# A change to a kernel

A Trainium2 kernel in raw Bass. Each change is traced through the code before it is run; then its result is given, and at the end why.

## The inputs

From the reference program:

~~~python
D_MODEL = 1024
BATCH = 1
SEQ = 512
DEPTH = 2
GRID_W = 64
CTX_LEN = 256
EPS = 1e-6
ADA_SCALE = 0.5
HEAD_DIM = 128
BLOCK = 128
A_Q_HEADS = 8
A_KV_HEADS = 2
A_REP = A_Q_HEADS // A_KV_HEADS
WINDOW = 128
B_Q_HEADS = 8
B_KV_HEADS = 2
B_REP = B_Q_HEADS // B_KV_HEADS
ROPE_THETA = 10000.0
A_Q = A_Q_HEADS * HEAD_DIM
A_KV = A_KV_HEADS * HEAD_DIM
B_Q = B_Q_HEADS * HEAD_DIM
B_KV = B_KV_HEADS * HEAD_DIM
ATTN_SPLITS = [A_Q, A_KV, A_KV, A_Q, B_Q, B_KV, B_KV, B_Q]
ATTN_IN = sum(ATTN_SPLITS)
ATTN_WIDTH = A_Q + B_Q
D_INNER = 2 * D_MODEL
SSM_HEAD_DIM = 64
SSM_HEADS = D_INNER // SSM_HEAD_DIM
SSM_GROUPS = 8
D_STATE = 128
D_CONV = 3
SSM_CHUNK = 128
CONV_DIM = D_INNER + 2 * SSM_GROUPS * D_STATE
SSM_SPLITS = [D_INNER, CONV_DIM, 2 * SSM_HEADS]
SSM_IN = sum(SSM_SPLITS)
kernel_name = "hybrid_ctx_prefix_attn_ssd_backbone"
_drawn_inputs = setup_inputs
def setup_inputs(seed: int = 0) -> dict:
    key = jax.random.key(seed)
    ks = jax.random.split(key, 24)
    na = (DEPTH + 1) // 2
    ns = DEPTH // 2
    nrm = lambda k, shape, scale: jax.random.normal(k, shape, jnp.float32) * scale
    dt0 = jnp.exp(jax.random.uniform(ks[16], (ns, 2, SSM_HEADS), jnp.float32, math.log(1e-3), math.log(1e-1)))
    return {
        "x": nrm(ks[0], (BATCH, SEQ, D_MODEL), 1.0),
        "c": nrm(ks[1], (BATCH, D_MODEL), 1.0),
        "ctx": nrm(ks[2], (BATCH, CTX_LEN, D_MODEL), 1.0),
        "c_ctx": nrm(ks[3], (D_MODEL,), 1.0),
        "w_ada": nrm(ks[4], (DEPTH, D_MODEL, 3 * D_MODEL), ADA_SCALE * D_MODEL ** -0.5),
        "b_ada": nrm(ks[5], (DEPTH, 3 * D_MODEL), 0.01),
        "norm_pre": 1.0 + nrm(ks[6], (DEPTH, D_MODEL), 0.05),
        "norm_post": 1.0 + nrm(ks[7], (DEPTH, D_MODEL), 0.05),
        "attn_w_in": nrm(ks[8], (na, D_MODEL, ATTN_IN), D_MODEL ** -0.5),
        "attn_w_out": nrm(ks[9], (na, ATTN_WIDTH, D_MODEL), ATTN_WIDTH ** -0.5),
        "attn_sink": nrm(ks[10], (na, A_Q_HEADS), 0.5),
        "attn_q_norm": 1.0 + nrm(ks[11], (na, HEAD_DIM), 0.05),
        "attn_k_norm": 1.0 + nrm(ks[12], (na, HEAD_DIM), 0.05),
        "ssm_w_in": nrm(ks[13], (ns, D_MODEL, SSM_IN), D_MODEL ** -0.5),
        "ssm_conv_w": nrm(ks[14], (ns, D_CONV, CONV_DIM), D_CONV ** -0.5),
        "ssm_conv_b": nrm(ks[15], (ns, CONV_DIM), 0.01),
        "ssm_dt_bias": dt0 + jnp.log(-jnp.expm1(-dt0)),
        "ssm_a_log": jnp.log(jax.random.uniform(ks[17], (ns, 2, SSM_HEADS), jnp.float32, 1.0, 16.0)),
        "ssm_d": 1.0 + nrm(ks[18], (ns, SSM_HEADS), 0.1),
        "ssm_norm": 1.0 + nrm(ks[19], (ns, D_INNER), 0.05),
        "ssm_w_out": nrm(ks[20], (ns, D_INNER, D_MODEL), D_INNER ** -0.5),
    }
def setup_inputs(seed=0):
    import zlib
    import numpy as np
    out = dict(_drawn_inputs(seed))
    spreads = {}
    factors = {'b_ada': 2.812,
     'norm_post': 2.793,
     'attn_sink': 8.0,
     'attn_q_norm': 8.0,
     'attn_k_norm': 8.0,
     'ssm_conv_b': 8.0,
     'ssm_d': 4.044,
     'ssm_norm': 4.054}
    for name, (base, spread) in spreads.items():
        noise = np.random.default_rng([zlib.crc32(name.encode()), seed]).standard_normal(out[name].shape)
        drawn = base * np.exp(spread * noise) if base else spread * noise
        out[name] = __import__('jax').numpy.asarray(drawn.astype(out[name].dtype))
    for name, factor in factors.items():
        out[name] = (out[name] * factor).astype(out[name].dtype)
    return out
~~~

## The kernel

This version passes the check below. Parts that the changes do not touch are left out, as marked.

~~~python
import concourse.bass as bass
from concourse import mybir
from contextlib import ExitStack
P = 128
D_MODEL, SEQ, CTX = 1024, 512, 256
TOK = CTX + SEQ
TT = TOK // P
CT = CTX // P
KT = D_MODEL // P
EPS = 1e-6
HEADS = 16
GROUPS = 4
SCALE = P ** -0.5
NR = 4
# ... lines 15 to 17 left out
SSM_GROUPS = 8
SSM_HEADS = 32
GH = SSM_HEADS // SSM_GROUPS
HD = 64
GW = GH * HD
LT = SEQ // P
DIRS = 2
# ... lines 25 to 32 left out
R_LOG, R_EA, R_WE, R_DEC, R_D = 0, 4, 8, 13, 18
TAB_ROWS = 19
STEPS = 5
# ... lines 36 to 38 left out
def build(nc, io):
    f32, f32r = mybir.dt.float32, mybir.dt.float32r
    ALU, ACT, AX = mybir.AluOpType, mybir.ActivationFunctionType, mybir.AxisListType
    PE_, V_, A_, G_ = nc.tensor, nc.vector, nc.scalar, nc.gpsimd
    ds = bass.ds
    keep = ExitStack()
    def sbuf(stack, name, shape, dt=f32):
        return stack.enter_context(nc.sbuf_tensor(name, shape, dt))
    def psum(name, shape):
        return keep.enter_context(nc.psum_tensor(name, shape, f32))
    def sem(name):
        return keep.enter_context(nc.semaphore(name))
    def f(ap):
        return ap.bitcast(f32)
    wraw = sbuf(keep, "wraw", [P, NR, KT, P])
    whi = sbuf(keep, "whi", [P, 2, KT, P], f32r)
# ... lines 55 to 135 left out
    for name, n in (("U", 3 * TOK + SEQ), ("sz", LT * GW), ("E", DIRS * GH * P), ("y1", 2 * GW), ("y2", GW),
                    ("y3", GW), ("yg", GW)):
        places[name] = x1flat[:, at:at + n]
        at += n
    U, sz, E, y1, y2, y3, yg = places.values()
    U = [U[:, i * TOK:min((i + 1) * TOK, 3 * TOK + SEQ)] for i in range(4)]
    with ExitStack() as s:
        rows1 = sbuf(s, "rows1", [P, NROWS - 8])
        TAB = sbuf(s, "TAB", [P, TAB_ROWS, 2 * SSM_HEADS])
        GP = sbuf(s, "GP", [P, TAB_ROWS, DIRS, GH])
        acu = sbuf(s, "acu", [P, TT, 2 * SSM_HEADS])
        ahi = sbuf(s, "ahi", [P, TT, 2 * SSM_HEADS], f32r)
        alo = sbuf(s, "alo", [P, TT, 2 * SSM_HEADS], f32r)
        aghi = sbuf(s, "aghi", [P, LT, DIRS, GH], f32r)
        aglo = sbuf(s, "aglo", [P, LT, DIRS, GH], f32r)
        trir = sbuf(s, "trir", [P, DIRS, P], f32r)
        onesr = sbuf(s, "onesr", [P, P], f32r)
        negr = sbuf(s, "negr", [P, DIRS, P], f32r)
        convh = sbuf(s, "convh", [P, 4 * 32])
        normh = sbuf(s, "normh", [P, 16])
        gtap = sbuf(s, "gtap", [P, 4, 4])
        gnorm = sbuf(s, "gnorm", [P, 2])
        xt = sbuf(s, "xt", [P, TT, GW])
        xthi = sbuf(s, "xthi", [P, LT, GW], f32r)
        xtlo = sbuf(s, "xtlo", [P, LT, GW], f32r)
        bthi = sbuf(s, "bthi", [P, TT, P], f32r)
        btlo = sbuf(s, "btlo", [P, TT, P], f32r)
        bfhi = sbuf(s, "bfhi", [P, 2, SEQ], f32r)
        bflo = sbuf(s, "bflo", [P, 2, SEQ], f32r)
        xw = sbuf(s, "xw", [P, 2, DIRS * GW])
        xwhi = sbuf(s, "xwhi", [P, 2, DIRS * GW], f32r)
        xwlo = sbuf(s, "xwlo", [P, 2, DIRS * GW], f32r)
        hcur = sbuf(s, "hcur", [P, DIRS * GW])
        hdec = sbuf(s, "hdec", [P, DIRS * GW])
        Hhi = sbuf(s, "Hhi", [P, LT, DIRS, GW], f32r)
        Hlo = sbuf(s, "Hlo", [P, LT, DIRS, GW], f32r)
        Wm = sbuf(s, "Wm", [P, GH * P])
# ... lines 173 to 179 stand in the diff
        ynm = sbuf(s, "ynm", [P, GW])
        yvv = sbuf(s, "yvv", [P, 2])
        yrs = sbuf(s, "yrs", [P, 2])
        YT = sbuf(s, "YT", [P, 2, SEQ])
    ph.close()
    ph = ExitStack()
    X2 = sbuf(ph, "X2", [P, TT, D_MODEL])
    with ExitStack() as s:
        Y1hi = sbuf(s, "Y1hi", [P, HEADS, SEQ], f32r)
        Y1lo = sbuf(s, "Y1lo", [P, HEADS, SEQ], f32r)
        Y1raw = sbuf(s, "Y1raw", [P, 2, SEQ])
        Yo1 = sbuf(s, "Yo1", [P, LT, D_MODEL])
        grow1 = sbuf(s, "grow1", [P, D_MODEL])
        junk3 = sbuf(s, "junk3", [P, 512])
        dg1 = sbuf(s, "dg1", [P, KT, P])
    s_small = sem("small_loaded")
    s_x = [sem(f"x_loaded{t}") for t in range(TT)]
    s_w = [sem(f"raw_weights_loaded{i}") for i in range(NR)]
    s_const = sem("constants_made")
    s_whi, s_wlo, s_wused = sem("weight_hi"), sem("weight_lo"), sem("weight_used")
    s_ada = sem("modulation_tile_done")
    s_c = sem("silu_c_step")
    s_mod = sem("modulation_columns")
    s_gain = sem("gain_columns")
    s_ssq, s_var, s_rstd = sem("sum_of_squares"), sem("variance"), sem("rstd")
    s_xn = sem("x_normed")
    s_xt, s_hs, s_hh, s_hl = sem("x_transposed"), sem("h_scaled"), sem("h_hi"), sem("h_lo")
    s_qc, s_ql, s_gc, s_gl = sem("q_ctx_proj"), sem("q_lat_proj"), sem("g_ctx_proj"), sem("g_lat_proj")
    s_rope = sem("rope_step")
    s_qhi, s_qlo = sem("q_hi"), sem("q_lo")
# ... lines 210 to 240 left out
    W_SSM = W_DT + 1
    W_OUT1 = W_SSM + 4 + 6 * SSM_GROUPS - 4
    USES_SSM = [n + 2 * KT // NR for n in USES_OUT0]
    TRI_STEPS = 11
    Q_OUT1 = W_OUT1 - W_SSM
    USES_OUT1 = [n + Q_OUT1 // 3 for n in USES_SSM[:3]] + [USES_SSM[3] + 1]
# ... lines 247 to 263 left out
    s_st, s_hd, s_hc, s_Hh, s_Hl = (sem("state_added"), sem("state_decayed"), sem("state_new"), sem("state_hi"),
                                    sem("state_lo"))
    s_r, s_e, s_ed, s_wm, s_m, s_mh, s_ml = (sem("log_decays"), sem("decays"), sem("decays_dt"), sem("decays_summed"),
                                             sem("cb_decayed"), sem("cb_decayed_hi"), sem("cb_decayed_lo"))
    s_yd, s_y1, s_y2, s_y3, s_yy = sem("y_chunk"), sem("y_off_scaled"), sem("y_diag_d"), sem("y_off_sum"), sem("y_sum")
    s_xD, s_yg, s_yq, s_yv, s_yr, s_yn = (sem("x_d"), sem("y_gated1"), sem("y_squares"), sem("y_variance"),
# ... lines 270 to 280 left out
    ybank = (psS[:, 0:512], psS[:, 512:1024])
# ... lines 282 to 289 left out
    def _(sp):
# ... lines 291 to 293 left out
        for t in range(NR):
            sp.dma_start(wraw[:, t], io["w_ada"][0, t]).then_inc(s_w[t], 16)
        for t in range(TT):
            sp.dma_start(X0[:, t, :], io["xc"][t]).then_inc(s_x[t], 16)
        for t in range(NR, ADA_EARLY):
            sp.wait_ge(s_ada, 2 * (t - NR + 1))
            sp.dma_start(wraw[:, t % NR], io["w_ada"][0, t]).then_inc(s_w[t % NR], 16)
# ... lines 301 to 304 left out
        def w_in_load(u):
            sp.dma_start(wraw[:, u % 2], io["w_in"][u]).then_inc(s_w[u % 2], 16)
        def late_load(n):
            sp.wait_ge(s_ada, 2 * (ADA_EARLY - 2 + n + 1))
            sp.dma_start(wraw[:, 2 + n % 2], io["w_ada_late"][n]).then_inc(s_w[2 + n % 2], 16)
# ... lines 310 to 327 left out
        def head_loads(j):
            for c in range(2):
                sp.wait_ge(s_wlo, W_HEAD0 + 2 * (j - 1) + c + 1)
                sp.dma_start(wraw[:, c], io["w_in"][NW_KV + 2 * j + c]).then_inc(s_w[c], 16)
# ... lines 332 to 336 left out
        for c in (2, 3):
            if c == 2:
                sp.wait_ge(s_ada, 4 * ADA)
            sp.dma_start(wraw[:, c], io["w_out0"][c]).then_inc(s_w[c], 16)
# ... lines 341 to 344 left out
        for c in range(2):
            sp.wait_ge(s_wlo, W_OUT0 - 2 + c + 1)
            sp.dma_start(wraw[:, c], io["w_out0"][c]).then_inc(s_w[c], 16)
# ... lines 348 to 353 left out
        for c in range(NR, 2 * KT):
            sp.wait_ge(s_wlo, W_OUT0 + c - NR + 1)
            sp.dma_start(wraw[:, c % NR], io["w_out0"][c]).then_inc(s_w[c % NR], 16)
        sp.wait_ge(s_wlo, W_OUT0 + 2 * KT)
        sp.dma_start(wraw[:, NR - 1, :, 0:2 * SSM_HEADS], io["w_dt"]).then_inc(s_w[NR - 1], 16)
        def tile_load(q, q3):
            sp.wait_ge(s_wlo, W_SSM + q - 2 if not (isinstance(q, int) and q < 3) else W_OUT0 + 2 * KT - 3 + q)
            sp.dma_start(wraw[:, q3], io["w_ssm"][q]).then_inc(s_w[q3], 16)
# ... lines 362 to 364 left out
        for t in range(LT):
            sp.dma_start(io["x1_spill"][t], X1[:, CT + t, :]).then_inc(s_x1s, 16)
# ... lines 367 to 383 left out
        def out1_load(c):
            if c < NR - 1:
                sp.wait_ge(s_wlo, W_OUT1 - 2 + c)
            elif c == NR - 1:
                sp.wait_ge(s_wlo, W_DT + 1)
            else:
                sp.wait_ge(s_wlo, W_OUT1 + c - NR + 1)
            sp.dma_start(wraw[:, c % NR], io["w_out1"][c]).then_inc(s_w[c % NR], 16)
# ... lines 392 to 403 left out
    def window(b, banded):
        if b < CT:
            lo = hi = 0
        elif banded:
            lo, hi = max(0, b - CT - 1), min(LT, b - CT + 2)
# ... lines 409 to 436 left out
    def _(act):
        def weight_hi(tile, par, slot, use):
            w = 2 * tile + par
            act.wait_ge(s_w[slot], 16 * use)
            free_hi_lo(act, w, par, tile)
            A_.activation(whi[:, par], wraw[:, slot], ACT.Copy).then_inc(s_whi, 1)
# ... lines 443 to 450 left out
        for t in range(TT):
            A_.activation(X0[:, t, :], X0[:, t, :], ACT.Copy, scale=rstd[:, 0, t:t + 1]).then_inc(s_xn, 1)
# ... lines 453 to 474 left out
        def q_hi(e, par):
            act.wait_ge(s_rope, e + 1)
            A_.activation(Qhi[:, par, :], QR[:], ACT.Copy).then_inc(s_qhi, 1)
# ... lines 478 to 486 left out
        for g in range(GROUPS):
# ... lines 488 to 495 left out
            A_.activation(TH[:, 0:CTX], psC[:, 0:CTX], ACT.Copy).then_inc(s_thc, 1)
            act.wait_ge(s_gl, g + 1)
            A_.activation(TH[:, CTX:TOK], psL[1][:, :], ACT.Copy).then_inc(s_thl, 1)
            weight_hi(g + 1, 1, 1, USES_ADA + g + 2)
            act.wait_ge(s_vt, g + 1)
            A_.activation(Vhi[:, :, g * P:(g + 1) * P], psT[:, 0:TOK].rearrange("p (t d) -> p t d", t=TT),
                          ACT.Copy).then_inc(s_vhi, 1)
# ... lines 503 to 506 left out
            A_.activation(Khi[:, g, :], QR[:], ACT.Copy).then_inc(s_qhi, 1)
# ... lines 508 to 514 left out
        def attention(r, last):
            for s in range(SLOTS + 3):
# ... lines 517 to 532 left out
                if 1 <= s <= SLOTS:
# ... lines 534 to 538 left out
                    A_.activation(PThi[:, a // P:TT, (pb % 2) * P:(pb % 2 + 1) * P],
                                  psT[:, a:TOK].rearrange("p (t q) -> p t q", q=P), ACT.Copy).then_inc(s_pth, 1)
# ... lines 541 to 564 left out
        for nh in range(2):
            for c in range(KT):
# ... lines 567 to 569 left out
                if nh == 0:
                    for k in (2 * c, 2 * c + 1):
                        act.wait_ge(s_yld[k % 2], 16 * (k // 2 + 1))
                        A_.activation(Yhi[:, k, :], Yraw[:, k % 2, :], ACT.Copy).then_inc(s_yh, 1)
                        if 1 <= k < HEADS - 1:
                            y_load(k + 1)
                if nh == 0 and c in (5, 7):
                    v = (c - 5) // 2
                    act.wait_ge(s_gr4, KT * (v + 1))
                    A_.activation(grow[:, v, :], psT[:, :], ACT.Copy).then_inc(s_gre, 1)
# ... lines 580 to 591 left out
        for t in range(TT):
            A_.activation(XN[:, t, :], X1[:, t, :], ACT.Copy, scale=rstd[:, 2, t:t + 1]).then_inc(s_xn, 1)
# ... lines 594 to 603 left out
        def ssm_hi(q, q3, q2):
            act.wait_ge(s_w[q3], 16 * (USES_SSM[q3] + 1) + 16 * q)
            A_.activation(whi[:, q2], wraw[:, q3], ACT.Copy).then_inc(s_whi, 1)
        act.wait_ge(s_w[NR - 1], 16 * (USES_SSM[NR - 1] + 1))
        out_chunk_done(act, 2 * KT - 2)
        A_.activation(whi[:, 0, :, 0:H2_], wraw[:, NR - 1, :, 0:H2_], ACT.Copy).then_inc(s_whi, 1)
        out_chunk_done(act, 2 * KT - 1)
        ssm_hi(0, 0, 1)
# ... lines 612 to 618 left out
        A_.activation(ahi[:], dt_a, ACT.Copy).then_inc(s_aa, 1)
# ... lines 620 to 623 left out
        A_.activation(acu[:], cF, ACT.Copy)
        A_.activation(TAB[:, R_EA:R_EA + LT, :], cF[:, CT:TT, :], ACT.Exp)
        for i in range(STEPS):
# ... lines 627 to 647 left out
        ssm_hi(0, 1, 0)
        for i in range(4):
# ... lines 650 to 652 left out
            if i < 2:
                ssm_hi(0 if i == 0 else 1, (2 + i) % 3, (1 + i) % 2)
            elif i == 2:
                ssm_hi(1, 1, 1)
            else:
                ssm_hi(1, 2, 0)
            conv_tanh(0, i, first=i == 0)
        def squares(g, c):
            act.wait_ge(s_yg, LT * g + c + 1)
            A_.activation(y1[:, 0:GW], yg, ACT.Square, accum_out=yss[:, 0:1]).then_inc(s_yq, 1)
        def y_norm(g, c):
            act.wait_ge(s_yr, LT * g + c + 1)
            A_.activation(ynm[:], yg, ACT.Copy, scale=yrs[:, 0:1]).then_inc(s_yn, 1)
        def y_out(g, c):
# ... lines 667 to 670 left out
            for i in range(2):
                last = A_.activation(YT[:, i, c * P:(c + 1) * P], psV[:, i * P:(i + 1) * P], ACT.Copy,
                                     scale=gnorm[:, i:i + 1])
            last.then_inc(s_yte, 1)
        def decays(g, c):
# ... lines 676 to 678 left out
            for d in range(DIRS):
                for h in range(GH):
                    x = slice((d * GH + h) * P, (d * GH + h + 1) * P)
                    last = A_.activation(E[:, x], psT[:, x], ACT.Exp, bias=GP[:, R_LOG + c, d, h:h + 1])
            last.then_inc(s_e, 1)
        def weighted_hi(g, i):
            act.wait_ge(s_xw, STEPS * g + i + 1)
            A_.activation(xwhi[:, i % 2], xw[:, i % 2], ACT.Copy).then_inc(s_xwh, 1)
        def cb_hi(g, c):
            act.wait_ge(s_m, LT * g + c + 1)
            if c:
                act.wait_ge(s_yd, LT * g + c)
            A_.activation(Mhi[:], Mf[:], ACT.Copy).then_inc(s_mh, 1)
        def ssd(g, last):
            G = g + 1
            ps = psT[:, 0:TOK].rearrange("p (t d) -> p t d", t=TT)
            for i in range(3):
                act.wait_ge(s_tx, 3 * g + i + 1)
                A_.activation(xt[:, :, i * P:(i + 1) * P] if i < 2 else bthi[:], ps, ACT.Copy).then_inc(s_txe, 1)
            act.wait_ge(s_txe, 3 * g + 2)
            A_.activation(xthi[:], xt[:, CT:TT, :], ACT.Copy).then_inc(s_txh, 1)
            weighted_hi(g, 0)
            weighted_hi(g, 1)
            act.wait_ge(s_zc, 2 * g + 1)
            if not last:
                ssm_hi(2 * g + 2, 0, 1)
            act.wait_ge(s_u, 4 * g + 4)
            A_.activation(bfhi[:, 0, :], U[2][:, CTX:TOK], ACT.Copy)
            A_.activation(bfhi[:, 1, :], U[3], ACT.Copy).then_inc(s_bfh, 1)
            act.wait_ge(s_zc, 2 * g + 2)
# ... lines 709 to 720 stand in the diff
                    weighted_hi(g, i + 2)
                if i:
# ... lines 723 to 728 stand in the diff
                if i == 2:
                    cb_hi(g, 0)
                if i == 3:
                    decays(g, 1)
                if i == 4 and not last:
                    conv_lat(G, 0)
            if not last:
                conv_ctx(G, 1)
                conv_tanh(G, 0)
                ssm_hi(2 * g + 2, 2, 1)
            for c in range(LT):
                if c < LT - 1:
                    cb_hi(g, c + 1)
                if c < LT - 2:
                    decays(g, c + 2)
                if c == 1 and not last:
                    conv_lat(G, 1)
                    ssm_hi(2 * g + 3, 0, 0)
                if c == 2 and not last:
                    conv_ctx(G, 2)
                    conv_tanh(G, 1)
                if c == 3 and not last:
                    conv_lat(G, 2)
                    ssm_hi(2 * g + 3, 1, 1)
                if c:
                    y_out(g, c - 1)
                squares(g, c)
                y_norm(g, c)
            if not last:
                conv_tanh(G, 2)
                conv_lat(G, 3)
            y_out(g, LT - 1)
            if not last:
                ssm_hi(2 * g + 3, 2, 0)
# ... lines 763 to 774 left out
        for nh in range(2):
            for c in range(KT):
                i = nh * KT + c
                if i >= 2:
                    act.wait_ge(s_w[i % NR], 16 * (USES_OUT1[i % NR] + i // NR + 1))
                    out1_chunk_done(act, i - 2)
                    A_.activation(whi[:, (W_OUT1 + i) % 2], wraw[:, i % NR], ACT.Copy).then_inc(s_whi, 1)
                if nh == 0:
                    for k in (2 * c, 2 * c + 1):
                        act.wait_ge(s_y1ld[k % 2], 16 * (k // 2 + 1))
                        A_.activation(Y1hi[:, k, :], Y1raw[:, k % 2, :], ACT.Copy).then_inc(s_yh, 1)
                        if 1 <= k < HEADS - 1:
                            y1_load(k + 1)
                if nh == 0 and c == 5:
                    act.wait_ge(s_gr1, KT)
                    A_.activation(grow1[:], psT[:, :], ACT.Copy).then_inc(s_gre1, 1)
# ... lines 791 to 797 left out
    def _(dve):
        dve.wait_ge(s_c, 1)
        V_.scalar_tensor_tensor(csilu[:], cth[:], 1.0, csilu[:], ALU.add, ALU.mult).then_inc(s_c, 1)
        def modulation(n, v, slot, tile):
            if n:
                dve.wait_ge(s_ada, n)
            V_.tensor_tensor_reduce(out=product[:], in0=wraw[:, slot].rearrange("p a b -> p (a b)"),
                                    in1=csilu[:, v, :], scale=0.5, scalar=0.0, op0=ALU.mult, op1=ALU.add,
                                    accum_out=mod[:, tile, v:v + 1]).then_inc(s_ada, 1)
        dve.wait_ge(s_c, 2)
        for t in range(ADA_EARLY):
            if t == ADA_EARLY // 2:
                dve.wait_ge(s_ssq, TT)
                V_.tensor_scalar(vvar[:, 0, 0:TT], ssq[:, 0, 0:TT], 1.0 / D_MODEL, EPS, ALU.mult,
                                 ALU.add).then_inc(s_var, 1)
            dve.wait_ge(s_w[t % NR], 16 * (t // NR + 1))
# ... lines 814 to 816 left out
        V_.tensor_tensor(mod[:, 0:ADA_EARLY, :], mod[:, 0:ADA_EARLY, :],
                         bcast2(col("b_ada", 0, ADA_EARLY), ADA_EARLY), ALU.add).then_inc(s_mod, 1)
        dve.wait_ge(s_mod, 1)
        V_.scalar_tensor_tensor(gain[:, 0], mod[:, KT:2 * KT, :], 1.0, bcast2(col("pre", 0, KT), KT),
                                ALU.add, ALU.mult).then_inc(s_gain, 1)
# ... lines 822 to 827 left out
        def rope(e):
# ... lines 829 to 835 left out
            V_.tensor_tensor(x, T1[:], T2[:], ALU.add).then_inc(s_rope, 1)
        def variance(u, factor=1.0):
            dve.wait_ge(s_nq, u + 1)
            V_.tensor_scalar(vq[:], psV[:, 0:TT], factor / P, factor * EPS, ALU.mult,
                             ALU.add).then_inc(s_vq, 1)
        def gate(e, par, part):
            if part == 0:
                dve.wait_ge(s_thc, e + 1)
                V_.scalar_tensor_tensor(SG[:, par, 0:CTX], TH[:, 0:CTX], 1.0, psC[:, 0:CTX], ALU.add,
                                        ALU.mult).then_inc(s_sgc, 1)
            else:
                dve.wait_ge(s_thl, e + 1)
                V_.scalar_tensor_tensor(SG[:, par, CTX:TOK], TH[:, CTX:TOK], 1.0, psL[1][:, :], ALU.add,
# ... lines 849 to 851 left out
        def late_modulation(n0, n1):
            for n in range(n0, n1):
                dve.wait_ge(s_w[2 + n % 2], 16 * (USES_ADA + n // 2 + 1))
# ... lines 855 to 878 left out
        V_.tensor_tensor(mod[:, ADA_EARLY:2 * ADA, :], mod[:, ADA_EARLY:2 * ADA, :],
                         bcast2(col("b_ada", ADA_EARLY, ADA_LATE), ADA_LATE), ALU.add).then_inc(s_adal, 1)
# ... lines 881 to 883 left out
        def attention(r, last):
            for s in range(SLOTS + 3):
# ... lines 886 to 907 left out
                if s < SLOTS:
                    hs, b = s // BLOCKS, s % BLOCKS
                    if hs < 2:
                        dve.wait_ge(s_es, 2 * BLOCKS * r + s + 1)
                        dve.wait_ge(s_ex, n + 1)
                        V_.tensor_tensor(eall[:, p], esum[:, p], esink[:, p], ALU.add).then_inc(s_ea, 1)
# ... lines 914 to 966 left out
        V_.tensor_tensor(ssq[:, 3, 0:TT], ssq[:, 1, 0:TT], ssq[:, 2, 0:TT], ALU.add).then_inc(s_var, 1)
        dve.wait_ge(s_var, 2)
        V_.tensor_scalar(vvar[:, 1, 0:TT], ssq[:, 3, 0:TT], 1.0 / D_MODEL, EPS, ALU.mult, ALU.add).then_inc(s_var, 1)
# ... lines 970 to 972 left out
        for t in range(TT):
            V_.scalar_tensor_tensor(Yo[:, t, :], Yo[:, t, :], rstd[:, 1, t:t + 1], grow[:, int(t < CT), :],
# ... lines 975 to 978 left out
            V_.tensor_tensor(X1[:, t, :], X1[:, t, :], Yo[:, t, :], ALU.add).then_inc(s_res, 1)
        dve.wait_ge(s_ssq, TT + TT)
        V_.tensor_scalar(vvar[:, 2, 0:TT], ssq[:, 0, 0:TT], 1.0 / D_MODEL, EPS, ALU.mult, ALU.add).then_inc(s_var, 1)
        V_.scalar_tensor_tensor(gain[:, 1], mod[:, ADA + KT:ADA + 2 * KT, :], 1.0, bcast2(col("pre", KT, KT), KT),
                                ALU.add, ALU.mult).then_inc(s_gain, 1)
# ... lines 984 to 998 left out
        V_.tensor_tensor(dt_x, psL[0][:, 0:TT * H2_].rearrange("p (t h) -> p t h", t=TT), rows_b(rows1[:, H2_:2 * H2_]),
                         ALU.add).then_inc(s_dt, 1)
# ... lines 1001 to 1003 left out
        V_.tensor_scalar(dt_u, dt_e, 1.0, None, ALU.add).then_inc(s_dt, 1)
        dve.wait_ge(s_dt, 5)
        V_.scalar_tensor_tensor(dt_e, dt_u, -1.0, dt_e, ALU.add, ALU.subtract).then_inc(s_ny, 1)
# ... lines 1007 to 1012 left out
        V_.scalar_tensor_tensor(dt_x, dt_x, 0.0, dt_l, ALU.max, ALU.add).then_inc(s_ny, 1)
# ... lines 1014 to 1016 left out
        V_.tensor_copy(TAB[:, R_D, 0:SSM_HEADS], rows1[:, 2 * H2_:2 * H2_ + SSM_HEADS])
        V_.memset(TAB[:, R_D, SSM_HEADS:H2_], 0.0)
# ... lines 1019 to 1025 left out
        V_.tensor_tensor(TAB[:, R_LOG:R_LOG + LT, :], dt_u[:, CT:TT, :], acu[:, CT:TT, :], ALU.subtract)
        dve.wait_ge(s_cum, 4)
        for i in range(STEPS):
# ... lines 1029 to 1033 left out
        def outer_taps(g, i, u, ps, n, mid, step, done, k):
            dve.wait_ge(mid, k + 1)
            V_.scalar_tensor_tensor(u[:, 1:n], ps[:, 0:n - 1], tap(0, i), u[:, 1:n], ALU.mult, ALU.add).then_inc(step, 1)
            dve.wait_ge(step, k + 1)
            V_.scalar_tensor_tensor(u[:, 0:n - 1], ps[:, 1:n], tap(2, i), u[:, 0:n - 1], ALU.mult,
                                    ALU.add).then_inc(done, 1)
# ... lines 1040 to 1043 left out
        def silu(g, i):
            dve.wait_ge(s_cth, 4 * g + i + 1)
            V_.scalar_tensor_tensor(U[i], CTH[:, 0:SEQ if i == 3 else TOK], 1.0, U[i], ALU.add, ALU.mult).then_inc(s_u, 1)
# ... lines 1047 to 1057 left out
        def variance1(g, c):
            dve.wait_ge(s_yq, LT * g + c + 1)
            V_.tensor_scalar(yvv[:, 0:1], yss[:, 0:1], 0.25 / GW, EPS, ALU.mult, ALU.add).then_inc(s_yv, 1)
        def by_head(ap, n):
            return ap.rearrange("p (h x) -> p h x", x=n)
        def per_head(ap, d0, d1, n):
            return ap.rearrange("p d h -> p (d h)")[:, d0 * GH:d1 * GH].unsqueeze(2).broadcast_to([P, (d1 - d0) * GH, n])
        dve.wait_ge(s_cum, 5)
        def weighted_lo(g, i):
            dve.wait_ge(s_xwh, STEPS * g + i + 1)
            V_.tensor_tensor(xwlo[:, i % 2], xw[:, i % 2], f(xwhi[:, i % 2]), ALU.subtract).then_inc(s_xwl, 1)
        def decay_sum(g, c):
            dve.wait_ge(s_e, LT * g + c + 1)
            V_.tensor_tensor(Wm[:], E[:, 0:GH * P], E[:, GH * P:2 * GH * P], ALU.add).then_inc(s_wm, 1)
        def cb_times(g, c):
            dve.wait_ge(s_wm, LT * g + c + 1)
            dve.wait_ge(s_cb, LT * g + c + 1)
            V_.tensor_tensor(by_head(Mf[:], P), by_head(Wm[:], P),
                             ybank[1][:, 0:P].unsqueeze(1).broadcast_to([P, GH, P]), ALU.mult).then_inc(s_m, 1)
# ... lines 1077 to 1079 left out
        def ssd(g, last):
# ... lines 1081 to 1083 left out
            V_.tensor_copy(GP[:], TAB[:].rearrange("p r (d h) -> p r d h", d=DIRS)[:, :, :, ds(GH * g, GH)]).then_inc(s_gp, 1)
            V_.tensor_copy(aghi[:], f(ahi[:]).rearrange("p t (d h) -> p t d h", d=DIRS)[:, CT:TT, :, ds(GH * g, GH)])
            V_.tensor_copy(aglo[:], f(alo[:]).rearrange("p t (d h) -> p t d h", d=DIRS)[:, CT:TT, :, ds(GH * g, GH)]).then_inc(s_gpa, 1)
            dve.wait_ge(s_txh, g + 1)
            V_.tensor_tensor(xtlo[:], xt[:, CT:TT, :], f(xthi[:]), ALU.subtract).then_inc(s_txl, 1)
# ... lines 1089 to 1096 left out
            V_.scalar_tensor_tensor(sz, thz[:], 1.0, psS[:, :], ALU.add, ALU.mult).then_inc(s_sz, 1)
            dve.wait_ge(s_gp, g + 1)
            for i in range(STEPS):
                if i:
                    dve.wait_ge(s_hc, STEPS * g + i)
                    V_.tensor_tensor(by_head(hdec[:], HD), by_head(hcur[:], HD), per_head(GP[:, R_DEC + i], 0, DIRS, HD),
                                     ALU.mult).then_inc(s_hd, 1)
                    dve.wait_ge(s_hd, (STEPS - 1) * g + i)
                dve.wait_ge(s_st, STEPS * g + i + 1)
                if i == 0:
                    V_.tensor_copy(hcur[:], ybank[0]).then_inc(s_hc, 1)
                else:
                    if i > 1:
                        dve.wait_ge(s_Hl, LT * g + i - 1)
                    V_.tensor_tensor(hcur[:], hdec[:], ybank[0], ALU.add).then_inc(s_hc, 1)
                if i + 2 < STEPS:
                    weighted_lo(g, i + 2)
                if i == 0:
                    decay_sum(g, 0)
                    cb_times(g, 0)
                if i == 2:
                    cb_lo(g, 0)
                if i == 3 and not last:
                    taps_ctx(G, 0)
            if not last:
                taps_lat(G, 0)
                taps_ctx(G, 1)
            dve.wait_ge(s_y1st, 16 * g + 16)
            decay_sum(g, 1)
            V_.tensor_copy(gnorm[:], normh[:, ds(2 * g, 2)]).then_inc(s_gn, 1)
            for c in range(LT):
# ... lines 1128 to 1134 stand in the diff
                if c < LT - 1:
                    cb_times(g, c + 1)
                dve.wait_ge(s_y1, n + 1)
                V_.tensor_tensor(y3, y1[:, 0:GW], y1[:, GW:2 * GW], ALU.add).then_inc(s_y3, 1)
                if c < LT - 1:
                    cb_lo(g, c + 1)
                dve.wait_ge(s_y3, n + 1)
                V_.tensor_tensor(y2, y2, y3, ALU.add).then_inc(s_yy, 1)
                dve.wait_ge(s_yy, n + 1)
                if c:
                    dve.wait_ge(s_yn, n)
                V_.tensor_tensor(yg, y2, sz[:, c * GW:(c + 1) * GW], ALU.mult).then_inc(s_yg, 1)
                if c < LT - 2:
                    decay_sum(g, c + 2)
                variance1(g, c)
                if c == 0 and not last:
                    silu(G, 0)
                if c == 1 and not last:
                    taps_lat(G, 1)
                if c == 2 and not last:
                    silu(G, 1)
                    taps_ctx(G, 2)
            if not last:
                taps_lat(G, 2)
                silu(G, 2)
                taps_lat(G, 3)
                silu(G, 3)
        with dve.Fori(0, SSM_GROUPS - 1) as g:
            ssd(g, False)
        ssd(SSM_GROUPS - 1, True)
# ... lines 1165 to 1175 left out
        V_.tensor_tensor(ssq[:, 3, 0:LT], ssq[:, 1, 0:LT], ssq[:, 2, 0:LT], ALU.add).then_inc(s_var, 1)
        dve.wait_ge(s_var, 5)
        V_.tensor_scalar(vvar[:, 3, 0:LT], ssq[:, 3, 0:LT], 1.0 / D_MODEL, EPS, ALU.mult, ALU.add).then_inc(s_var, 1)
# ... lines 1179 to 1182 left out
        for t in range(LT):
# ... lines 1184 to 1186 left out
            V_.tensor_tensor(X2[:, t, :], X2[:, t, :], Yo1[:, t, :], ALU.add).then_inc(s_res, 1)
    @block.gpsimd
    def _(pool):
        G_.memset(half[:], -0.5).then_inc(s_yst, STORED)
        G_.memset(ones[:], 1.0).then_inc(s_const, 1)
        G_.memset(ident[:], 0.0).then_inc(s_const, 1)
        G_.memset(nothing[:], 0.0).then_inc(s_y1st, 16)
        pool.wait_ge(s_const, 2)
        G_.affine_select(out=ident[:], in_=ident[:], compare_op=ALU.not_equal, fill=1.0, base=0,
                         pattern=[[-1, P]], channel_multiplier=1).then_inc(s_const, 1)
        pool.wait_ge(s_const, 3)
        G_.tensor_copy(identr[:], ident[:]).then_inc(s_const, 1)
        def inv_sqrt(dst, src, n, done):
            G_.tensor_tensor(dst, src, half[:, 0:n], ALU.pow).then_inc(done, 1)
        def weight_lo(w, par, slot):
            pool.wait_ge(s_whi, w + 1)
            G_.tensor_tensor(wlo[:, par], wraw[:, slot], f(whi[:, par]), ALU.subtract).then_inc(s_wlo, 1)
# ... lines 1204 to 1207 left out
        for m in range(2):
            sign = 1 - 2 * m
            G_.memset(T2[:, m * P:(m + 1) * P], 0.0).then_inc(s_mask, 1)
            pool.wait_ge(s_mask, 3 * m + 1)
            G_.affine_select(out=T2[:, m * P:(m + 1) * P], in_=T2[:, m * P:(m + 1) * P], compare_op=ALU.is_ge,
                             fill=MASKED, base=0, pattern=[[sign, P]], channel_multiplier=-sign).then_inc(s_mask, 1)
            pool.wait_ge(s_mask, 3 * m + 2)
            G_.tensor_copy(maskr[:, m, :], T2[:, m * P:(m + 1) * P]).then_inc(s_mask, 1)
        weight_lo(0, 0, 0)
        weight_lo(1, 1, 1)
# ... lines 1218 to 1220 left out
        def q_lo(e, par):
            pool.wait_ge(s_qhi, e + 1)
            G_.tensor_tensor(Qlo[:, par, :], QR[:], f(Qhi[:, par, :]), ALU.subtract).then_inc(s_qlo, 1)
        for g in range(GROUPS):
            weight_lo(2 * g + 2, 0, 0)
            weight_lo(2 * g + 3, 1, 1)
# ... lines 1227 to 1229 left out
        for c in range(2):
            weight_lo(W_HEAD0 + 2 + c, c, c)
        def attention(r, last):
            for s in range(SLOTS + 3):
# ... lines 1234 to 1239 left out
                if not skip(hs := due(s, 4, 5)):
                    weight_lo(W_HEAD0 + 2 * (GROUPS * r + hs + 2), 0, 0)
                if not skip(hs := due(s, 7, 8)):
                    weight_lo(W_HEAD0 + 2 * (GROUPS * r + hs + 2) + 1, 1, 1)
# ... lines 1244 to 1246 left out
        for w in range(W_OUT0 + 2, W_OUT0 + 2 * KT):
            weight_lo(w, w % 2, (w - W_OUT0) % NR)
# ... lines 1249 to 1253 left out
        pool.wait_ge(s_whi, W_DT + 1)
        G_.tensor_tensor(wlo[:, 0, :, 0:H2_], wraw[:, NR - 1, :, 0:H2_], f(whi[:, 0, :, 0:H2_]),
                         ALU.subtract).then_inc(s_wlo, 1)
        weight_lo(W_SSM, 1, 0)
        pool.wait_ge(s_hl, KT + KT)
        G_.tensor_copy(onesr[:], ones[:]).then_inc(s_tri, 1)
        tri = xt[:, 0, 0:P]
        n = 1
        for d in range(DIRS):
            sign = 1 - 2 * d
            for base, fill, dst in ((ones[:], 0.0, trir[:, d, :]), (None, MASKED, negr[:, d, :])):
                if base is None:
                    pool.wait_ge(s_tri, n)
                    G_.memset(tri, 0.0).then_inc(s_tri, 1)
                    n += 1
                    base = tri
                pool.wait_ge(s_tri, n)
                G_.affine_select(out=tri, in_=base, compare_op=ALU.is_ge, fill=fill, base=0, pattern=[[sign, P]],
                                 channel_multiplier=-sign).then_inc(s_tri, 1)
                pool.wait_ge(s_tri, n + 1)
                G_.tensor_copy(dst, tri).then_inc(s_tri, 1)
                n += 2
        for q in range(1, 6):
            weight_lo(W_SSM + q, (W_SSM + q) % 2, q % 3)
        def by_head(ap, n):
            return ap.rearrange("p (h x) -> p h x", x=n)
        def per_head(ap, n):
            return ap.unsqueeze(2).broadcast_to([P, ap.shape[1], n])
        def ssd(g, last):
            w = W_SSM + 6 + 6 * g
            G = g + 1
            pool.wait_ge(s_gp, g + 1)
            pool.wait_ge(s_txe, 3 * g + 2)
            weighted(g, 0)
# ... lines 1288 to 1313 stand in the diff
                    weight_lo(w + 4, 1, 1)
                pool.wait_ge(s_yv, n + 1)
# ... lines 1316 to 1321 stand in the diff
            for d, u in ((0, FWD[i]), (1, BWD[i])):
                done = G_.tensor_tensor(by_head(xw[:, i % 2, d * GW:(d + 1) * GW], HD), by_head(xt[:, u, :], HD),
                                        per_head(GP[:, R_WE + i, d, :], HD), ALU.mult)
            done.then_inc(s_xw, 1)
        def state_lo(g, i):
            pool.wait_ge(s_Hh, LT * g + i)
            G_.tensor_tensor(Hlo[:, i - 1, 0, :], hcur[:, 0:GW], f(Hhi[:, i - 1, 0, :]), ALU.subtract)
            G_.tensor_tensor(Hlo[:, LT - i, 1, :], hcur[:, GW:2 * GW], f(Hhi[:, LT - i, 1, :]),
                             ALU.subtract).then_inc(s_Hl, 1)
        with pool.Fori(0, SSM_GROUPS - 1) as g:
            ssd(g, False)
        ssd(SSM_GROUPS - 1, True)
        for c in range(2, 2 * KT):
            weight_lo(W_OUT1 + c, (W_OUT1 + c) % 2, c % NR)
        pool.wait_ge(s_var, 6)
        inv_sqrt(rstd[:, 3, 0:LT], vvar[:, 3, 0:LT], LT, s_rstd)
    @block.tensor
    def _(pe):
        def mm3(out, a_hi, a_lo, b_hi, b_lo, start, stop):
            PE_.matmul(out, a_hi, b_hi, start=start, stop=False, skip_group_check=True)
            PE_.matmul(out, a_hi, b_lo, start=False, stop=False, skip_group_check=True)
            return PE_.matmul(out, a_lo, b_hi, start=False, stop=stop, skip_group_check=True)
        pe.wait_ge(s_const, 4)
        pe.wait_ge(s_xn, TT)
        for k in range(KT):
            ps = (psS, psT)[k % 2]
            if k >= 2:
                pe.wait_ge(s_hs, k - 1)
            for t in range(TT):
                last = PE_.transpose(ps[:, t * P:(t + 1) * P], X0[:, t, k * P:(k + 1) * P], ident[:])
            last.then_inc(s_xt, 1)
        def project(e, kind, part, k0, k1, w, done):
# ... lines 1354 to 1356 left out
            for i in range(k0, k1):
# ... lines 1358 to 1360 left out
                a = (whi, whi, wlo)[m][:, par, k, :]
# ... lines 1362 to 1374 left out
        def lat_bank_free(e, kind):
# ... lines 1376 to 1378 left out
            elif isinstance(e, int) and e <= GROUPS:
# ... lines 1380 to 1383 left out
        def tile_ready(w):
            pe.wait_ge(s_whi, w + 1)
# ... lines 1386 to 1425 left out
        def scores(r, s):
# ... lines 1427 to 1435 left out
            if hi > lo:
                keys = slice(CTX + lo * P, CTX + hi * P)
                i = b - CT
# ... lines 1439 to 1455 left out
        def values(r, pair):
# ... lines 1457 to 1463 left out
            todo = [(c, SEQ // P + c, 0, 2) for c in range(CT)]
            if q:
# ... lines 1466 to 1468 left out
                for kt in range(min(lo0, lo1), max(hi0, hi1)):
                    in0, in1 = lo0 <= kt < hi0, lo1 <= kt < hi1
                    if in0 and in1 and slot(kt, lo0, a0) == slot(kt, lo1, a1):
                        todo.append((CT + kt, slot(kt, lo0, a0), 0, 2))
                    else:
                        if in0:
                            todo.append((CT + kt, slot(kt, lo0, a0), 0, 1))
                        if in1:
                            todo.append((CT + kt, slot(kt, lo1, a1), 1, 2))
# ... lines 1478 to 1483 left out
        def next_part(r, s, h, last):
            hs = min(s // BLOCKS, GROUPS - 1)
            if last and hs == GROUPS - 1:
                return
            e, w = GROUPS + GROUPS * r + hs + 1, W_HEAD0 + 2 * (GROUPS * r + hs + 1)
            at = 2 * (s - hs * BLOCKS) + h
            if hs < GROUPS - 1:
                i0, i1 = 8 * at, 8 * at + 8
            else:
                i0, i1 = (6 * at, 6 * at + 6) if at < 12 else (72 + 12 * ((at - 12) // 2), 72 + 12 * ((at - 12) // 2) + 12)
                if at >= 12 and h == 1:
                    return
            kind, part, i0 = i0 // 48, i0 // 24 % 2, i0 % 24
            i1 = i0 + (8 if hs < GROUPS - 1 else 6 if at < 12 else 12)
            if i0 == 0 and part == 0:
                tile_ready(w + kind)
                ctx_bank_free(e, kind)
            if i0 == 0 and part == 1:
                lat_bank_free(e, kind)
            project(e, kind, part, i0, i1, w + kind, ((s_qc, s_gc), (s_ql, s_gl))[part][kind])
        def attention(r, last):
            for s in range(SLOTS + 2):
# ... lines 1506 to 1510 left out
                next_part(r, s, 0, last)
                if 1 <= s <= SLOTS:
                    transposes(r, s - 1)
                next_part(r, s, 1, last)
# ... lines 1515 to 1521 left out
        for nh in range(2):
            for c in range(KT):
                w = W_OUT0 + nh * KT + c
                tile_ready(w)
                for kk in range(2):
                    k = 2 * c + kk
                    wh = whi[:, w % 2, 4 * kk:4 * kk + 4, :].rearrange("p a b -> p (a b)")
# ... lines 1529 to 1565 left out
        for t in range(TT):
            for k in range(KT):
                q = slice(t * P, (t + 1) * P)
                last = mm3(psL[0][:, t * H2_:(t + 1) * H2_], h1hi[:, k, q], h1lo[:, k, q], whi[:, 0, k, 0:H2_],
# ... lines 1570 to 1582 left out
        def project1(g, i, part, k0, k1, q2):
            toks = slice(0, CTX) if part == 0 else slice(CTX, TOK)
            out = psC[:, 0:CTX] if part == 0 else psL[i % 2][:, :]
            for j in range(k0, k1):
                k, m = divmod(j, 3)
                last = PE_.matmul(out, (whi, whi, wlo)[m][:, q2, k, :], (h1hi, h1lo, h1hi)[m][:, k, toks],
# ... lines 1589 to 1591 left out
        def tile_start(g, i, part, w, first):
# ... lines 1593 to 1597 left out
            elif not (first and i < 2):
# ... lines 1599 to 1609 left out
        def ssd(g, last_group):
# ... lines 1611 to 1618 left out
            def z(half, cs):
                for c in cs:
                    q = slice((CT + c) * P, (CT + c + 1) * P)
                    for kk in range(KT // 2):
                        k = half * KT // 2 + kk
                        slot = (1, 0)[half]
                        wh = whi[:, slot, 2 * kk:2 * kk + 2, :].rearrange("p a b -> p (a b)")
                        wl = wlo[:, slot, 2 * kk:2 * kk + 2, :].rearrange("p a b -> p (a b)")
                        last = mm3(psS[:, c * GW:(c + 1) * GW], h1hi[:, k, q], h1lo[:, k, q], wh, wl,
                                   k == 0 and c % 2 == 0, k == KT - 1)
                return last
            def next_part(p):
                if last_group:
                    return
                i, part = ((0, 0), (0, 1), (1, 0), (1, 1), (2, 0), (2, 1), (3, 1))[p // 2]
                if p % 2 == 0:
                    tile_start(G, i, part, W_SSM + 6 + 6 * g + i, False)
                project1(G, i, part, 12 * (p % 2), 12 * (p % 2) + 12, (1, 0, 1, 0)[i])
# ... lines 1637 to 1651 left out
            def cb(c):
                q = slice(c * P, (c + 1) * P)
                mm3(ybank[1][:, 0:P], bfhi[:, 0, q], bflo[:, 0, q], bfhi[:, 1, q], bflo[:, 1, q], True,
# ... lines 1655 to 1665 left out
            pe.wait_ge(s_sz, g + 1)
            pe.wait_ge(s_bfl, g + 1)
            cb(0)
            for i in range(STEPS):
                pe.wait_ge(s_xwl, STEPS * g + i + 1)
                if i:
                    pe.wait_ge(s_hc, STEPS * g + i)
                for d, u in ((0, FWD[i]), (1, BWD[i])):
                    x = slice(d * GW, (d + 1) * GW)
                    last = mm3(ybank[0][:, x], bthi[:, u, :], btlo[:, u, :], xwhi[:, i % 2, x], xwlo[:, i % 2, x],
                               True, True)
                last.then_inc(s_st, 1)
                if i == 2:
                    log_decays(1)
                next_part(i)
            next_part(STEPS)
            pe.wait_ge(s_txl, g + 1)
            for c in range(LT):
                n = LT * g + c
                pe.wait_ge(s_ml, n + 1)
                for h in range(GH):
                    x, m = slice(h * HD, (h + 1) * HD), slice(h * P, (h + 1) * P)
                    last = mm3(ybank[1][:, P + h * HD:P + (h + 1) * HD], Mhi[:, m], Mlo[:, m], xthi[:, c, x],
                               xtlo[:, c, x], True, True)
                last.then_inc(s_yd, 1)
                if c == 0:
                    pe.wait_ge(s_hc, STEPS * (g + 1))
                    pe.wait_ge(s_Hl, LT * (g + 1))
                else:
                    pe.wait_ge(s_y1, n)
# ... lines 1696 to 1707 stand in the diff
            y_transposed(g, LT - 1)
        def y_transposed(g, c):
            pe.wait_ge(s_yn, LT * g + c + 1)
            if c:
                pe.wait_ge(s_yte, LT * g + c)
            for i in range(2):
                last = PE_.transpose(psV[:, i * P:(i + 1) * P], ynm[:, i * P:(i + 1) * P], ident[:])
            last.then_inc(s_yt, 1)
        with pe.Fori(0, SSM_GROUPS - 1) as g:
            ssd(g, False)
        ssd(SSM_GROUPS - 1, True)
        for nh in range(2):
            for c in range(KT):
                i = nh * KT + c
                tile_ready(W_OUT1 + i)
                for kk in range(2):
                    k = 2 * c + kk
                    sl = (W_OUT1 + i) % 2
                    wh = whi[:, sl, 4 * kk:4 * kk + 4, :].rearrange("p a b -> p (a b)")
                    wl = wlo[:, sl, 4 * kk:4 * kk + 4, :].rearrange("p a b -> p (a b)")
                    if nh == 0:
                        pe.wait_ge(s_yl, HEADS + k + 1)
                    for t in range(LT):
                        if k == 0 and nh == 1:
                            pe.wait_ge(s_yo, 2 * TT + t + 1)
                        q = slice(t * P, (t + 1) * P)
                        last = mm3(tok_bank[t], Y1hi[:, k, q], Y1lo[:, k, q], wh, wl, k == 0, k == HEADS - 1)
                        if k == HEADS - 1:
                            last.then_inc(s_half, 1)
                if c < KT - 1:
# ... lines 1738 to 1813 left out
~~~

## The check

Each version is built for the chip and then run in the instruction-level simulator with its race detector on. The run must end, and the outputs must be finite and agree with the reference within bounds. A version can fail by a data race, a semaphore race, a deadlock, NaN or inf, wrong values, a read of memory that it has not written, or a refusal by the build. The simulator fills memory that was never written with NaN and refuses most reads of bytes that still belong to an earlier tile.

## Change 1, to the kernel above

~~~diff
--- before.py
+++ after.py
@@ -173,7 +173,7 @@
         Mf = sbuf(s, "Mf", [P, GH * P])
         Mhi = sbuf(s, "Mhi", [P, GH * P], f32r)
         Mlo = sbuf(s, "Mlo", [P, GH * P], f32r)
-        xD = sbuf(s, "xD", [P, GW])
+        xD = sbuf(s, "xD", [P, 2, GW])
         thz = sbuf(s, "thz", [P, LT * GW])
         CTH = sbuf(s, "CTH", [P, TOK])
         yss = sbuf(s, "yss", [P, 2])
@@ -709,12 +709,6 @@
             A_.activation(thz[:], psS[:, :], ACT.Tanh, scale=0.5).then_inc(s_tz, 1)
             act.wait_ge(s_gp, g + 1)
             decays(g, 0)
-            if not last:
-                ssm_hi(2 * g + 2, 1, 0)
-            else:
-                for c in range(2):
-                    act.wait_ge(s_w[c], 16 * (USES_OUT1[c] + 1))
-                    A_.activation(whi[:, (W_OUT1 + c) % 2], wraw[:, c], ACT.Copy).then_inc(s_whi, 1)
             for i in range(STEPS):
                 if i + 2 < STEPS:
                     act.wait_ge(s_st, STEPS * g + i + 1)
@@ -723,6 +717,12 @@
                     act.wait_ge(s_hc, STEPS * g + i + 1)
                     A_.activation(Hhi[:, i - 1, 0, :], hcur[:, 0:GW], ACT.Copy)
                     A_.activation(Hhi[:, LT - i, 1, :], hcur[:, GW:2 * GW], ACT.Copy).then_inc(s_Hh, 1)
+                if i == 0 and not last:
+                    ssm_hi(2 * g + 2, 1, 0)
+                elif i == 0:
+                    for c in range(2):
+                        act.wait_ge(s_w[c], 16 * (USES_OUT1[c] + 1))
+                        A_.activation(whi[:, (W_OUT1 + c) % 2], wraw[:, c], ACT.Copy).then_inc(s_whi, 1)
                 if i == 2 and not last:
                     act.wait_ge(s_nh, G + 3)
                     conv_ctx(G, 0)
@@ -1128,7 +1128,7 @@
                 n = LT * g + c
                 dve.wait_ge(s_xD, n + 1)
                 dve.wait_ge(s_yd, n + 1)
-                V_.tensor_tensor(y2, ybank[1][:, P:P + GW], xD[:], ALU.add).then_inc(s_y2, 1)
+                V_.tensor_tensor(y2, ybank[1][:, P:P + GW], xD[:, c % 2], ALU.add).then_inc(s_y2, 1)
                 dve.wait_ge(s_yof, n + 1)
                 V_.tensor_tensor(by_head(y1, HD), by_head(ybank[0], HD), per_head(GP[:, R_EA + c], 0, DIRS, HD),
                                  ALU.mult).then_inc(s_y1, 1)
@@ -1288,26 +1288,24 @@
             weighted(g, 1)
             if not last:
                 weight_lo(w, 1, 0)
-            else:
-                weight_lo(W_OUT1, W_OUT1 % 2, 0)
             weighted(g, 2)
             weighted(g, 3)
+            weighted(g, 4)
             if not last:
                 weight_lo(w + 1, 0, 1)
             else:
-                weight_lo(W_OUT1 + 1, (W_OUT1 + 1) % 2, 1)
-            state_lo(g, 1)
-            weighted(g, 4)
-            for i in range(2, STEPS):
+                for c in range(2):
+                    weight_lo(W_OUT1 + c, (W_OUT1 + c) % 2, c)
+            for i in range(1, STEPS):
                 state_lo(g, i)
             if not last:
                 weight_lo(w + 2, 1, 2)
             for c in range(LT):
                 n = LT * g + c
-                if c:
-                    pool.wait_ge(s_y2, n)
-                G_.tensor_tensor(by_head(xD[:], HD), by_head(xt[:, CT + c, :], HD), per_head(GP[:, R_D, 0, :], HD),
-                                 ALU.mult).then_inc(s_xD, 1)
+                if c == 0:
+                    times_d(g, 0)
+                if c < LT - 1:
+                    times_d(g, c + 1)
                 if c == 1 and not last:
                     weight_lo(w + 3, 0, 0)
                 if c == 3 and not last:
@@ -1316,6 +1314,11 @@
                 inv_sqrt(yrs[:, 0:1], yvv[:, 0:1], 1, s_yr)
             if not last:
                 weight_lo(w + 5, 0, 2)
+        def times_d(g, c):
+            if c >= 2:
+                pool.wait_ge(s_y2, LT * g + c - 1)
+            G_.tensor_tensor(by_head(xD[:, c % 2], HD), by_head(xt[:, CT + c, :], HD), per_head(GP[:, R_D, 0, :], HD),
+                             ALU.mult).then_inc(s_xD, 1)
         def weighted(g, i):
             if i >= 2:
                 pool.wait_ge(s_xwl, STEPS * g + i - 1)
@@ -1696,12 +1699,12 @@
                 q = slice(c * P, (c + 1) * P)
                 mm3(ybank[0], bfhi[:, 1, q], bflo[:, 1, q], Hhi[:, c].rearrange("p d x -> p (d x)"),
                     Hlo[:, c].rearrange("p d x -> p (d x)"), True, True).then_inc(s_yof, 1)
+                next_part(6 + 2 * c)
                 if c < LT - 1:
                     pe.wait_ge(s_y2, n + 1)
                     cb(c + 1)
                 if c < LT - 2:
                     log_decays(c + 2)
-                next_part(6 + 2 * c)
                 if c:
                     y_transposed(g, c - 1)
                 next_part(7 + 2 * c)
~~~

### Trace

**1. The diff in order.**
- `xD` goes from `[P, GW]` to `[P, 2, GW]`, 1,024 more bytes per partition.
- ACT: `ssm_hi(2 * g + 2, 1, 0)`, or in the last group the two W_OUT1 copies, moves from before the STEPS loop to the end of trip i=0. It touches whi, wraw, s_w and s_whi.
- DVE: the y2 add reads `xD[:, c % 2]`.
- Pool: `weighted(g, 4)` moves ahead of the second `weight_lo` and of `state_lo(g, 1)`. In the last group both W_OUT1 subtractions follow all `weighted` calls.
- Pool: `times_d` makes xD one chunk ahead, with a new wait on s_y2.
- PE: `next_part(6 + 2 * c)` moves ahead of `wait_ge(s_y2, n + 1)`, `cb(c + 1)` and `log_decays(c + 2)`.

**2. Space and operands.** The printed tensors of this stack come to about 97.5 KB with the new xD. The persistent tensors, rows1 and the peaks of other phases are partly left out, so the total cannot be formed; growth is 1 KiB. `xD[:, c % 2]` is `[P, 256]`, the same indexing form as `xw[:, i % 2]`. Pool reads and writes only SBUF here. DVE adds one PSUM input (`ybank[1]`) and one SBUF input, within the one-PSUM-input rule. `times_d` is defined before `ssd` is called in the Fori.

**3. Could `weighted(g, 4)` block Pool before `state_lo(g, 1)`?** For i=4 its wait is `s_xwl >= 5g+3`, met by `weighted_lo(g, 2)`. DVE issues that in trip i=0 (`if i + 2 < STEPS`), after `s_st >= 5g+1`, and it needs `s_xwh >= 5g+3`. ACT gives that in its own trip i=0 through `weighted_hi(g, 2)`, which needs `s_xw >= 5g+3` from Pool's `weighted(g, 2)`, issued earlier. PE reaches s_st = 5g+1 with only `s_xwl >= 5g+1`. The first need for `state_lo(g, 1)` is DVE trip i=2, `wait_ge(s_Hl, LT * g + 1)`, two trips after the line that frees Pool. No cycle. The overwrite of `xw[:, 0]` is covered as well: `weighted_lo(g, 2)` read it, and that waited for the ACT read.

**4. Does the moved ACT copy close a loop?** Pool's `weight_lo(w + 1, 0, 1)` needs `s_whi >= w+2`, now given at the end of ACT trip i=0. Before it ACT needs s_st = 5g+1 and s_xw = 5g+3. Pool has already issued weighted 2 by then, and weighted 3 and 4 need s_xwl 5g+2 and 5g+3, neither of which needs s_whi = w+2. The s_w[1] load follows an s_wlo count already passed: the load of tile w+1 waits for `W_SSM + q - 2`, which is w-1. PE first wants tile w+1 at p=4, in trip i=4, and that trip already needs weighted 4. The order holds.

**5. Is whi[0] free at the copy?** z half 1 used slot 0, and ACT still passes `wait_ge(s_zc, 2 * g + 2)` before the loop. The removed block carried no wait except those on s_w, which move with it. wlo[0] is written only after s_whi reaches w+2, hence after the same z. The s_whi order is unchanged: w, w+1, then w+2 after the loop.

**6. The last group, g=7.** w = W_SSM+48 = W_OUT1. ACT makes both copies at the end of trip 0, and Pool waits for s_whi W_OUT1+1 and W_OUT1+2 after weighted 4. ACT needs the loads of out1 chunks 0 and 1, which wait on s_wlo W_OUT1-2 and W_OUT1-1, counts finished in group 6. `state_lo(7, 1)` then waits for `s_Hh >= 29`, from ACT trip 1. PE does not need the W_OUT1 tiles until after the group. This closes too.

**7. state_lo and hcur.** Step i=2 of DVE waits s_Hl 4g+1 before writing hcur, and `state_lo(g, 1)` reads version 1 after `s_Hh >= 4g+1`. Steps 3 and 4 are alike. The last version is protected in the next group because PE waited for `s_Hl >= LT * (g + 1)` before its later work. Delay of `state_lo(g, 1)` costs time only.

**8. xD slots by hand.** Pool trip c=0 issues `times_d(0)` into slot 0 and `times_d(1)` into slot 1 with no s_y2 wait. Trip c=1 issues chunk 2 into slot 0 after s_y2 ≥ 4g+1, which is exactly the read of chunk 0. Trip c=2 issues chunk 3 into slot 1 after s_y2 ≥ 4g+2, the read of chunk 1. Trip c=3 issues none. That makes four increments a group, so DVE's `s_xD >= n+1` matches chunk n. All increments come from one engine and the wait is a threshold, so being one ahead is harmless.

**9. Across groups: can chunks 0 and 1 overwrite unread xD?** Slots 0 and 1 were last read for chunks 2 and 3 of group g-1. Pool passed `wait_ge(s_yv, n + 1)` for n=4(g-1)+3. That increment follows s_yq, which follows s_yg, then `s_yy`, whose add uses the y2 already made from xD. The reads are finished by a semaphore chain. xt and GP are read earlier than before, and DVE's s_xD waits still cover those reads.

**10. PE: next_part before s_y2.** The parts are c=0: p=6, tile 1 lat, psL[1]; c=1: p=8, tile 2 ctx, psC; c=2: p=10, tile 2 lat, psL[0]; c=3: p=12, tile 3, psL[1]. At c=3 no cb or log_decays exists, so the order there is unchanged.
- p=6 needs psL[1] free from the previous group's tile 3 taps, which DVE issued at its end.
- p=8 needs `taps_ctx(G, 1)`, issued before DVE's chunk loop, and PE has already seen s_y2 of chunk 0. Tile w+2 is made by ACT and Pool before their chunk loops.
- p=10 needs `taps_lat(G, 0)`, also before the loop.

None of these producers needs `cb(c + 1)` of the same trip. The body of `tile_start` is partly left out; its unseen waits are not guessed.

**11. PSUM during the moved part.** psL and psC are not ybank. While DVE reads `ybank[1]` for y2, PE writes ybank[0] or the projection banks. `cb(c + 1)` still waits for s_y2 n+1, and the next diagonal product waits for `s_ml`, which follows `cb_times`. The bank-level separation that the Trainium skill's PSUM page asks for is kept.

**12. Weighing.** No printed line yields a cycle, a race or a stale value. The riskiest new access is `times_d` writing slots 0 and 1 at a group's start without an s_y2 wait; `pool.wait_ge(s_yv, n + 1)` of the previous chunk 3 closes it. The remaining doubts are the unformed SBUF total and the hidden lines of `tile_start`. The forecast is a pass.

Verdict before the run: it passes the check (chance of passing: 88 in 100).

### Result

The version passed the check.

## Why change 1 passed

A near version deadlocked:

~~~text
DeadlockException: Deadlock detected!
simulate(): machine quiescent with 22 timeline(s) still parked — deadlock:
  core 0 I-1784: parked on SemWait { wait: SyncWait { sync_type: semaphore, id: 208, ant_name: Some("x_weighted"), wait_mode: sem_ge_imm, wait_value: Some(38), wait_reg: None }, receive_overhead_ns: 8 }
  core 0 I-3717: parked on SemWait { wait: SyncWait { sync_type: semaphore, id: 209, ant_name: Some("x_weighted_hi"), wait_mode: sem_ge_imm, wait_value: Some(38), wait_reg: None }, receive_overhead_ns: 7 }
[cut]
~~~

From that version to this one:

~~~diff
--- before.py
+++ after.py
@@ -1289,6 +1289,4 @@
             if not last:
                 weight_lo(w, 1, 0)
-            else:
-                weight_lo(W_OUT1, W_OUT1 % 2, 0)
             weighted(g, 2)
             weighted(g, 3)
@@ -1297,5 +1295,6 @@
                 weight_lo(w + 1, 0, 1)
             else:
-                weight_lo(W_OUT1 + 1, (W_OUT1 + 1) % 2, 1)
+                for c in range(2):
+                    weight_lo(W_OUT1 + c, (W_OUT1 + c) % 2, c)
             for i in range(1, STEPS):
                 state_lo(g, i)
~~~

The place most open to breakage is the last group, because ACT's W_OUT1 copies moved to the end of trip i=0, behind `weighted_hi(g, i + 2)`.

At g=7 that call waits for `STEPS * g + i + 1` with i=2, which is 38. Pool's third increment of the group must come from `weighted(g, 2)`. The passing version issues it with no W_OUT1 subtraction in front. Both `weight_lo(W_OUT1 + c, ...)` calls stand after `weighted(g, 4)`.

The near version kept `weight_lo(W_OUT1, W_OUT1 % 2, 0)` ahead of `weighted(g, 2)`. It waits `s_whi, w + 1`, and ACT raises that only after `weighted_hi`. ACT and Pool then wait on each other. The message shows `x_weighted` parked at 38, and `x_weighted_hi` at 38, which is DVE's `weighted_lo(g, 2)` behind it. Pool's own wait is in the cut part, so its place is likely, not shown.

In groups 0 to 6, `weight_lo(w, 1, 0)` may stay in front, since `ssm_hi(2 * g + 2, 0, 1)` feeds it before the loop. The original kernel kept the early call safe by making the W_OUT1 copies before the STEPS loop. The rule, from the code: two in-order queues must not each place the instruction that the other waits for behind a wait that only the other's later instructions meet.

On a chip. No chip run of this version is shown, and a pass in the simulator leaves that open.

The trace in hindsight. The forecast was right. Step 6 decided it: both W_OUT1 subtractions come after weighted 4, so ACT's trip 0 can finish. Step 4 settles the ordinary groups, though it states "Pool has already issued weighted 2 by then" without naming `ssm_hi(2 * g + 2, 0, 1)`, the copy that feeds the subtraction in front. Recounted: 97,536 bytes, s_Hh 29, W_SSM+48, and the s_y2 values 4g+1 and 4g+2 all hold. Step 2 left the SBUF total open and step 10 rested on partly hidden `tile_start`; the pass settles both for the build and the simulator.

To carry over. When a producer moves behind a wait on one in-order queue, check on the other queue that its consumer does not stand before the instruction that meets that wait. Trace the last-iteration branch separately, since its producer may move where the ordinary branch keeps an early one.
